# A change to a kernel

A Trainium2 kernel in raw Bass. Each change is traced through the code before it is run; then its result is given, and at the end why.

## The inputs

From the reference program:

~~~python
D_MODEL = 1024
BATCH = 1
SEQ = 256
DEPTH = 1
N_HEADS = 8
QK_NOPE_DIM = 64
QK_ROPE_DIM = 32
V_HEAD_DIM = 64
Q_LORA_RANK = 384
KV_LORA_RANK = 256
ROPE_BASE = 10000.0
Q_BLOCK = 128
QK_DIM = QK_NOPE_DIM + QK_ROPE_DIM
ATTN_WIDTH = N_HEADS * V_HEAD_DIM
CONV_CHANNELS = 512
CONV_KERNEL = 31
N_GROUPS = 4
EXPERTS_PER_GROUP = 8
TOP_K_IN_GROUP = 2
D_EXPERT = 128
EPS = 1e-6
SPLIT_POINTS = tuple(int(v) for v in np.cumsum([Q_LORA_RANK, KV_LORA_RANK, QK_ROPE_DIM, 2 * CONV_CHANNELS]))
IN_COLS = Q_LORA_RANK + KV_LORA_RANK + QK_ROPE_DIM + 2 * CONV_CHANNELS + 2 * D_MODEL
DEPTH_2 = 2
CHUNK = 64
N_MIXERS = 2
GDN_QK_HEADS = 8
GDN_V_HEADS = 16
GDN_HEAD_DIM = 128
GDN_QK_WIDTH = GDN_QK_HEADS * GDN_HEAD_DIM
GDN_V_WIDTH = GDN_V_HEADS * GDN_HEAD_DIM
GDN_CONV_CH = 2 * GDN_QK_WIDTH + GDN_V_WIDTH
GDN_IN_WIDTH = GDN_CONV_CH + GDN_V_WIDTH + 2 * GDN_V_HEADS
CONV_WIDTH = 4
FOX_HEADS = 16
FOX_HEAD_DIM = 64
FOX_WIDTH = FOX_HEADS * FOX_HEAD_DIM
def setup_inputs(seed=0):
    out = dict(first_inputs(seed))
    for name, value in second_inputs(seed + 1).items():
        if name != "x":
            out[name + "_2"] = value
    return out
def setup_inputs(seed=0):
    import zlib
    import numpy as np
    out = dict(_drawn_inputs(seed))
    spreads = {}
    factors = {'ada_b': 3.096,
     'norm1_g': 8.0,
     'norm2_g': 5.966,
     'q_norm_g': 8.0,
     'kv_norm_g': 8.0,
     'conv_b': 8.0,
     'conv_ln_g': 8.0,
     'conv_ln_b': 8.0,
     'router_group_b': 8.0,
     'router_expert_b': 8.0,
     'final_norm_g': 2.706,
     'ada_b_2': 3.192,
     'a_norm_w_2': 3.118,
     'b_qn_w_2': 8.0,
     'b_kn_w_2': 8.0,
     'b_f_bias_2': 27.64}
    for name, (base, spread) in spreads.items():
        noise = np.random.default_rng([zlib.crc32(name.encode()), seed]).standard_normal(out[name].shape)
        drawn = base * np.exp(spread * noise) if base else spread * noise
        out[name] = __import__('jax').numpy.asarray(drawn.astype(out[name].dtype))
    for name, factor in factors.items():
        out[name] = (out[name] * factor).astype(out[name].dtype)
    return out
~~~

## The kernel

This version passes the check below. Parts that the changes do not touch are left out, as marked.

~~~python
from contextlib import ExitStack
import numpy as np
import concourse.bass as bass
from concourse import mybir
F32 = mybir.dt.float32
F32R = mybir.dt.float32r
I32 = mybir.dt.int32
ALU = mybir.AluOpType
ACT = mybir.ActivationFunctionType
AXX = mybir.AxisListType.X
T = 256
D = 1024
EPS = 1e-6
RING = 20480
LATE = 8192
NLOAD = 8
BIG = 1.0e30
NEG = -3.0e38
CONSTS = ("ident", "ones", "blkU", "blk1", "triU", "sel0", "sel1", "big", "m0", "m1", "m2", "m3", "m4", "m5",
          "m0T", "fox", "perm")
CIDX = {n: i * 128 for i, n in enumerate(CONSTS)}
NCONST = 128 * len(CONSTS) + 1
VECS = [("c", 8), ("c_2", 8), ("ada_b", 48), ("ada_b_2", 48), ("norm1_g", 8), ("norm2_g", 8), ("q_norm_g", 3),
        ("kv_norm_g", 2), ("conv_w", 124), ("conv_b", 4), ("conv_ln_g", 4), ("conv_ln_b", 4), ("final_norm_g", 8),
        ("norm_w_2", 16), ("a_conv_w_2", 128), ("a_norm_w_2", 1), ("b_qn_w_2", 1), ("b_kn_w_2", 1),
        ("final_norm_w_2", 8), ("freq", 1)]
VIDX = {}
_n = 0
for _name, _k in VECS:
    VIDX[_name] = _n
    _n += _k
NVEC = _n
ROWS = [("router_group_b", 4), ("router_expert_b", 32), ("a_A_log_2", 16), ("a_dt_bias_2", 16), ("b_f_bias_2", 16)]
RIDX = {}
_n = 0
for _name, _k in ROWS:
    RIDX[_name] = _n
    _n += _k
NROW = _n
def chunks():
    out = []
    def add(name, src, rows, *cols):
        out.append((name, src, rows, cols))
    def ada(a, b):
        for j in range(a, b):
            add(f"ada{j}", "ada_w", (0, D), (512 * j, 512 * j + 512))
    def ada2(layer, a, b):
        for j in range(a, b):
            add(f"ada2_{layer}_{j}", f"ada_w_2.{layer}", (0, D), (512 * j, 512 * j + 512))
    ada(0, 4)
    add("cv0", "w_in", (0, D), (672, 928), (1184, 1440))
    add("cv1", "w_in", (0, D), (928, 1184), (1440, 1696))
    add("in0", "w_in", (0, D), (0, 512))
    add("in1", "w_in", (0, D), (512, 672))
    add("gt0", "w_in", (0, D), (1696, 2208))
    add("uq", "w_uq", (0, 384), (0, 768))
    add("ukv", "w_ukv", (0, 256), (0, 1024))
    for j in range(6):
        ada(4 + j, 5 + j)
        if j % 2 and j < 6:
            add(f"gt{j // 2 + 1}", "w_in", (0, D), (1696 + 512 * (j // 2 + 1), 2208 + 512 * (j // 2 + 1)))
    add("wo", "w_o_attn", (0, 512), (0, 1024))
    add("wco", "w_conv_out", (0, 512), (0, 1024))
    add("wout0", "w_out", (0, D), (0, 512))
    add("wout1", "w_out", (0, D), (512, 1024))
    rest = [(0, j) for j in range(10, 12)] + [(1, j) for j in range(12)]
    for e in range(32):
        add(f"ex{e}", f"expert.{e}", None, (0, 3072))
        if e == 0:
            add("rt", "router", (0, D), (0, 36))
        if e % 2 == 1 and rest:
            layer, j = rest.pop(0)
            if layer == 0:
                ada(j, j + 1)
            else:
                ada2(j // 6, j % 6, j % 6 + 1)
    def halves(name, src, c0, c1):
        for x, c in (("a", c0), ("b", c1)):
            add(name + x, src, (0, D), (c, c + 256))
    for g in range(4):
        halves(f"gqk{g}", "a_w_in_2", 256 * g, 1024 + 256 * g)
        if g == 0:
            add("ba", "a_w_in_2", (0, D), (6144, 6176))
        halves(f"gv{g}", "a_w_in_2", 2048 + 512 * g, 2304 + 512 * g)
        halves(f"gz{g}", "a_w_in_2", 4096 + 512 * g, 4352 + 512 * g)
    for i in range(8):
        add(f"ao{i}", "a_w_out_2", (256 * i, 256 * i + 256), (0, 1024))
    for g in range(4):
        halves(f"fqk{g}", "b_w_in_2", 256 * g, 1024 + 256 * g)
        if g == 0:
            add("ff", "b_w_in_2", (0, D), (4096, 4112))
        halves(f"fvz{g}", "b_w_in_2", 2048 + 256 * g, 3072 + 256 * g)
    for i in range(4):
        add(f"bo{i}", "b_w_out_2", (256 * i, 256 * i + 256), (0, 1024))
    return out
def sizes():
    at, out = 0, {}
    for name, _, rows, cols in chunks():
        n = sum(b - a for a, b in cols) * ((rows[1] - rows[0]) // 128 if rows else 1)
        out[name] = (at, n)
        at += 128 * n
    return out, at
class Work:
    def __init__(self, nc, ctx):
        self.nc, self.ctx = nc, ctx
        self.q = {e: [] for e in ("pe", "act", "dve", "pool", "sp")}
        self.sem = {}
        self.count = {}
        self.seen = {e: {} for e in self.q}
    def counter(self, key):
        if key not in self.sem:
            self.sem[key] = self.ctx.enter_context(self.nc.semaphore(f"s_{key}"))
            self.count[key] = 0
        return self.sem[key]
    def put(self, eng, waits, fn, key=None, by=1):
        key = key or eng
        sem = self.counter(key)
        need = {}
        stack = [waits]
        while stack:
            w = stack.pop()
            if w is None:
                continue
            if isinstance(w, list):
                stack.extend(w)
            else:
                need[w[0]] = max(need.get(w[0], 0), w[1])
        ws = []
        for k, v in need.items():
            if k == "pe" and eng == "pe":
                continue
            if self.seen[eng].get(k, 0) < v:
                self.seen[eng][k] = v
                ws.append((self.sem[k], v))
        self.count[key] += by
        self.q[eng].append((ws, fn, sem, by))
        return (key, self.count[key])
    def now(self, *engs):
        return [(e, self.count[e]) for e in engs if self.count.get(e)]
    def run(self, eng, e):
        for ws, fn, sem, by in self.q[eng]:
            for s, v in ws:
                e.wait_ge(s, v)
            fn(e).then_inc(sem, by)
def build_program(nc, ins, out):
    ctx = ExitStack()
    with ctx:
        W = Work(nc, ctx)
        for k in ("pe", "act", "dve", "pool"):
            W.counter(k)
        def sb(name, shape, dt=F32):
            return ctx.enter_context(nc.sbuf_tensor(name, shape, dt))
        cst = sb("cst", [128, NCONST])
        vec = sb("vec", [128, NVEC])
        row = sb("row", [128, NROW])
        xT = sb("xT", [128, 8, T])
        hT = sb("hT", [128, 8, T])
        adaT = sb("adaT", [128, 48])
        ada2T = sb("ada2T", [128, 48])
        cact = sb("cact", [128, 16])
        modA = sb("modA", [128, 8])
        rstd = sb("rstd", [128, 2, T])
        small = sb("small", [128, 1024])
        tmpb = sb("tmpb", [128, 512])
        tmpc = sb("tmpc", [128, 512])
        sqn = sb("sqn", [128, 512])
        with ExitStack() as part:
            ring = part.enter_context(nc.sbuf_tensor("ring", [128, RING], F32))
        sb("ring_start", [128, LATE])
        xH2 = sb("xH2", [128, 8, T], F32R)
        xL2 = sb("xL2", [128, 8, T], F32R)
        wH2 = sb("wH2", [128, 2, 2048], F32R)
        wL2 = sb("wL2", [128, 2, 2048], F32R)
        with ExitStack() as part:
            def sb1(name, shape, dt=F32):
                return part.enter_context(nc.sbuf_tensor(name, shape, dt))
            arena = sb1("arena", [128, 17408])
            St = sb1("St", [128, 4, 4, 128])
            vnw = sb1("vnw", [128, 2, 4, 128])
            Ein = sb1("Ein", [128, 4, 2, 128])
            sz = sb1("sz", [128, 4, 256])
        with ExitStack() as part:
            sb1("below", [128, 3072])
            hidH = sb1("hidH", [128, 2, T], F32R)
            xH = sb1("xH", [128, 8, T], F32R)
            upH = sb1("upH", [128, 2, 2048], F32R)
            upL = sb1("upL", [128, 2, 2048], F32R)
            dnH = sb1("dnH", [128, 2, 1024], F32R)
            dnL = sb1("dnL", [128, 2, 1024], F32R)
            xL = sb1("xL", [128, 8, T], F32R)
            hidL = sb1("hidL", [128, 2, T], F32R)
            cTH = sb1("cTH", [32, T], F32R)
            cTL = sb1("cTL", [32, T], F32R)
            eyeR = sb1("eyeR", [32, 32], F32R)
        accs = [sz[:, 2 * i:2 * i + 2, :].rearrange("p i n -> p (i n)") for i in range(2)]
        banks = [ctx.enter_context(nc.psum_tensor(f"bank{i}", [128, 512], F32)) for i in range(8)]
        def C(name, p=128, n=128):
            return cst[0:p, CIDX[name]:CIDX[name] + n]
        def vcol(name, j=0, n=1):
            return vec[:, VIDX[name] + j:VIDX[name] + j + n]
        def tt(eng, o, a, b, op, w):
            return W.put(eng, w, lambda e: e.tensor_tensor(o, a, b, op))
        def stt(o, a, s, b, op0, op1, w):
            return W.put("dve", w, lambda e: e.scalar_tensor_tensor(o, a, s, b, op0, op1))
        def ts(eng, o, a, s1, s2, op0, op1, w):
            if op1 is None:
                return W.put(eng, w, lambda e: e.tensor_scalar(o, a, s1, None, op0))
            return W.put(eng, w, lambda e: e.tensor_scalar(o, a, s1, s2, op0, op1))
        def act(o, a, func, w, scale=1.0, bias=0.0, accum=None):
            if accum is not None:
                return W.put("act", w, lambda e: e.activation(o, a, func, scale=scale, bias=bias, accum_out=accum))
            return W.put("act", w, lambda e: e.activation(o, a, func, scale=scale, bias=bias))
        def cp(eng, o, a, w):
            if eng == "act":
                return W.put("act", w, lambda e: e.activation(o, a, ACT.Copy))
            return W.put(eng, w, lambda e: e.tensor_copy(o, a))
        def red(o, a, op, w):
            return W.put("dve", w, lambda e: e.tensor_reduce(o, a, AXX, op))
        def rcp(o, a, w):
            return W.put("dve", w, lambda e: e.reciprocal(o, a))
        def mms(lst, w):
            def fn(e):
                last = None
                for o, l, r, s, p in lst:
                    last = e.matmul(o, l, r, start=s, stop=p, skip_group_check=True)
                return last
            return W.put("pe", w, fn)
        def trs(lst, w):
            def fn(e):
                last = None
                for o, a in lst:
                    n = a.shape[0]
                    last = e.transpose(o, a, cst[0:n, CIDX["ident"]:CIDX["ident"] + n])
                return last
            return W.put("pe", w, fn)
        free = [(i, []) for i in range(8)]
        def take():
            i, w = free.pop(0)
            return i, w
        def give(i, *toks):
            free.append((i, list(toks)))
        place, total = sizes()
        order = [c[0] for c in chunks()]
        loaded = {}
        released = {}
        state = {"n": 0}
        spot, at = {}, 0
        for name in order:
            k = place[name][1]
            if at + k > (LATE if order.index(name) >= order.index("gqk0a") else RING):
                at = 0
            spot[name] = (at, at + k)
            at += k
        def before(n):
            lo, hi = spot[order[n]]
            out_ = [order[n - NLOAD]] if n >= NLOAD else []
            for m in range(n - 1, max(-1, n - 40), -1):
                a0, a1 = spot[order[m]]
                if a0 < hi and lo < a1:
                    out_.append(order[m])
                    if a0 <= lo:
                        break
            return out_
        def issue():
            n = state["n"]
            name = order[n]
            off, k = place[name]
            dst = ring[:, spot[name][0]:spot[name][1]]
            src = ins["wts"][off:off + 128 * k].rearrange("(p n) -> p n", n=k)
            loaded[name] = W.put("sp", [released[m] for m in before(n)], lambda e: e.dma_start(dst, src),
                                 key=f"ld{n % NLOAD}", by=16)
            state["n"] = n + 1
        def fill(upto=10 ** 6):
            while state["n"] < min(len(order), upto) and all(m in released for m in before(state["n"])):
                issue()
        def chunk(name, kt):
            fill()
            assert name in loaded, name
            ap = ring[:, spot[name][0]:spot[name][1]].rearrange("p (k n) -> p k n", k=kt)
            return ap, loaded[name]
        def done(name, tok):
            released[name] = tok
            fill()
        t_vec = W.put("sp", [], lambda e: e.dma_start(vec[:, :], ins["vec"]), key="lvec", by=16)
        posb = small[:, 0:256].bitcast(I32)
        posc = small[:, 256:258].bitcast(I32)
        t_pos = W.put("act", [], lambda e: e.dma_start(posb, ins["pos"].broadcast_to([128, T])), key="lpos", by=16)
        t_posc = W.put("act", [], lambda e: e.dma_start(posc, ins["posc"]), key="lposc", by=16)
        fill(2)
        t_cst = W.put("sp", [], lambda e: e.dma_start(cst[:, :], ins["cst"]), key="lcst", by=16)
        t_x = W.put("sp", [], lambda e: e.dma_start(xT[:, :, :], ins["xT"]), key="lx", by=16)
        t_row = W.put("act", [], lambda e: e.dma_start(row[:, :], ins["row"].broadcast_to([128, NROW])), key="lrow", by=16)
        fill()
        def silu_c():
            a = act(cact[:, 0:8], vcol("c", 0, 8), ACT.Silu, [t_vec])
            return act(cact[:, 8:16], vcol("c_2", 0, 8), ACT.Silu, [t_vec, a])
        t_c = silu_c()
        acc_free = [None, None]
        closes = [[], []]
        def close_ada(stage=None):
            for i in ((0, 1) if stage is None else (stage,)):
                while closes[i]:
                    closes[i].pop(0)()
        acc_n = [0]
        def ada_gen(name, dst, bias, c0, out):
            ap, tl = chunk(name, 8)
            s = acc_n[0] % 2
            acc_n[0] += 1
            acc = accs[s]
            for k in range(8):
                if k == 2:
                    close_ada(0)
                if k == 6:
                    close_ada(1)
                w_ = [tl, t_c, acc_free[s]]
                if k == 0:
                    t = ts("dve", acc, ap[:, 0, :], cact[:, c0:c0 + 1], None, ALU.mult, None, w_)
                else:
                    t = stt(acc, ap[:, k, :], cact[:, c0 + k:c0 + k + 1], acc, ALU.mult, ALU.add, [t])
                if k % 2 and k < 7:
                    yield
            done(name, t)
            def columns():
                b, wb = take()
                t2 = mms([(banks[b][:, n:n + 1], acc[:, 128 * n:128 * n + 128], C("ones", 128, 1), True, True)
                          for n in range(4)], [t, wb, t_cst])
                acc_free[s] = t2
                def close():
                    t3 = tt("dve", dst, banks[b][:, 0:4], bias, ALU.add, [t2, t_vec])
                    give(b, t3)
                    out.append(t3)
                closes[1].append(close)
            closes[0].append(columns)
            yield
        def ada1(j, out):
            return ada_gen(f"ada{j}", adaT[:, 4 * j:4 * j + 4], vcol("ada_b", 4 * j, 4), 0, out)
        def ada2(i, out):
            return ada_gen(f"ada2_{i // 6}_{i % 6}", ada2T[:, 4 * i:4 * i + 4], vcol("ada_b_2", 4 * i, 4), 8, out)
        def stat(sq, n, width, w, lhs=None):
            b, wb = take()
            l = C("ones") if lhs is None else lhs
            t = mms([(banks[b][:, 0:width], l, sq(i), i == 0, i == n - 1) for i in range(n)], [wb, t_cst] + w)
            return b, t
        def root(o, p, scale, w):
            t = act(o, p, ACT.Ln, w, scale=scale, bias=epsc)
            return t, act(o, o, ACT.Exp, [t], scale=-0.5)
        epsc = cst[:, NCONST - 1:NCONST]
        class Stats:
            def __init__(self, gcol=None, at=0, w=None):
                self.g, self.w = gcol, w
                self.sq = arena[:, at:at + 2048].rearrange("p (k t) -> p k t", k=8)
                self.b, self.wb = take()
                self.pend, self.n, self.last = [], 0, None
                self.free = {}
            def square(self, k, w):
                t = [act(self.sq[:, k % 4, :], xT[:, k, :], ACT.Square, [w, self.free.get(k % 4), t_sq[0], self.w])]
                if self.g is not None:
                    t.append(act(self.sq[:, 4 + k % 4, :], xT[:, k, :], ACT.Square, [w], scale=self.g(k)))
                self.pend.append((k, t))
            def mm(self):
                k, t = self.pend.pop(0)
                p = banks[self.b]
                n = self.n
                lst = [(p[:, 0:256], C("ones"), self.sq[:, k % 4, :], n == 0, n == 7)]
                if self.g is not None:
                    lst.append((p[:, 256:512], C("ones"), self.sq[:, 4 + k % 4, :], False, n == 7))
                self.last = mms(lst, [t, self.wb, t_cst])
                self.free[k % 4] = self.last
                self.n += 1
            def run(self, gen, lag=2):
                for _ in gen:
                    while len(self.pend) > lag:
                        self.mm()
                while self.pend:
                    self.mm()
                assert self.n == 8
        t_sq = [None]
        def modulate(r, A, B, w, wfree, o, wx):
            out_t = []
            for k in range(8):
                t3 = stt(o[:, k, :], xT[:, k, :], A(k), r, ALU.mult, ALU.mult, [w, wfree, wx[k]])
                if B is not None:
                    t3 = act(o[:, k, :], o[:, k, :], ACT.Identity, [t3], bias=B(k))
                out_t.append(t3)
            return out_t
        def modulate2(r, A, B, w, wfree, wx, oh, ol, wo):
            out_h, out_x = [], []
            for k in range(8):
                y = stt(hT[:, k, :], xT[:, k, :], A(k), r, ALU.mult, ALU.mult, [w, wfree, wx[k]])
                a = act(oh[:, k, :], hT[:, k, :], ACT.Identity, [y, wo], bias=B(k))
                l = stt(ol[:, k, :], hT[:, k, :], B(k), oh[:, k, :].bitcast(F32), ALU.add, ALU.subtract, [a, wo])
                out_x.append(l)
                out_h.append(ts("pool", hT[:, k, :], hT[:, k, :], B(k), None, ALU.add, None, [l]))
            return out_h, out_x
        def norm_mod2(S_, A, B, wx, wA, wfree, oh, ol, wo):
            t1, t2 = root(rstd[:, 0, :], banks[S_.b][:, 0:T], 1.0 / D, [S_.last, wfree])
            give(S_.b, t1)
            t_sq[0] = S_.last
            return modulate2(rstd[:, 0, :], A, B, [t2, wA], wfree, wx, oh, ol, wo)
        def norm_mod(S_, A, B, wx, wA, wfree, o=None):
            o = hT if o is None else o
            t1, t2 = root(rstd[:, 0, :], banks[S_.b][:, 0:T], 1.0 / D, [S_.last, wfree])
            give(S_.b, t1)
            t_sq[0] = S_.last
            return modulate(rstd[:, 0, :], A, B, [t2, wA], wfree, o, wx)
        def tile_mm(p, lhs, rhs, kt, w, each_k=None):
            if each_k is None:
                return mms([(p, lhs(k), rhs(k), k == 0, k == kt - 1) for k in range(kt)], w)
            for k in range(kt):
                t = mms([(p, lhs(k), rhs(k), k == 0, k == kt - 1)], [w, each_k[k]])
            return t
        def linear(name, kt, rhs, wr, tiles, sink, rows=128, each_k=None):
            ap, tl = chunk(name, kt)
            n = 0
            while n < len(tiles):
                b, wb = take()
                toks = []
                for s in range(min(2, len(tiles) - n)):
                    c0 = tiles[n + s]
                    p = banks[b][0:rows, 256 * s:256 * s + 256]
                    t = tile_mm(p, lambda k: ap[:, k, c0:c0 + rows], rhs, kt, [tl, wb] + wr, each_k)
                    each_k = None
                    if n + s == len(tiles) - 1:
                        done(name, t)
                    toks.append((n + s, p, t))
                    yield
                done_t = [toks[-1][2]]
                for j, p, _ in toks:
                    done_t = [sink(j, p, done_t), toks[-1][2]]
                give(b, *done_t)
                n += len(toks)
        def each(gen):
            for _ in gen:
                pass
        def weave(main, *others):
            acc = [0.0] * len(others)
            for n_ in main:
                for i, (g, r) in enumerate(others):
                    acc[i] += r * (1 if n_ is None else n_)
                    while acc[i] >= 1:
                        acc[i] -= 1
                        next(g, None)
        H = lambda k: hT[:, k, :]
        def high(o, x, w):
            return act(o, x, ACT.Copy, w)
        def low(eng, o, x, h, w):
            return tt(eng, o, x, h.bitcast(F32), ALU.subtract, w)
        def three(p, wh_, wl_, xh, xl, start, stop):
            return [(p, wh_, xh, start, False), (p, wl_, xh, False, False), (p, wh_, xl, False, stop)]
        late = [n for n in order[order.index("gqk0a"):] if n not in ("ba", "ff")]
        split, used = {}, {}
        late_w = []
        def splitter():
            for i, name in enumerate(late):
                ap, tl_ = chunk(name, 1)
                split[name] = []
                w = [used[late[i - 2]]] if i >= 2 else late_w
                for q in range(4):
                    c = slice(512 * q, 512 * q + 512)
                    if name[0] in "fab" and q == 0:
                        a = cp("dve", wH2[:, i % 2, c], ap[:, 0, c], [tl_, w])
                    else:
                        a = high(wH2[:, i % 2, c], ap[:, 0, c], [tl_, w])
                    eng = "dve" if (q == 3 and name[0] == "f") or (q % 2 and name[0] in "ab") or (q == 3 and i < 2) else "pool"
                    split[name].append(low(eng, wL2[:, i % 2, c], ap[:, 0, c], wH2[:, i % 2, c], [a]))
                    if q == 3:
                        done(name, list(split[name]))
                    yield
        spg = splitter()
        def ahead(name, n):
            i = late.index(name) + 1
            for _ in range(n):
                if i < len(late) and len(split.get(late[i], ())) < 4:
                    next(spg)
        def parts(name, kt):
            while len(split.get(name, ())) < 4:
                next(spg)
            s_ = late.index(name) % 2
            v = lambda x: x[:, s_, :].rearrange("p (k n) -> p k n", k=kt)
            return v(wH2), v(wL2), split[name]
        def split_x(src, w, engs=("dve", "pool"), at=0):
            out_ = []
            for k in range(src.shape[1]):
                wk = [w[k] if isinstance(w, list) and len(w) == src.shape[1] else w, x_free]
                a = high(xH2[:, at + k, :], src[:, k, :], wk)
                out_.append(low(engs[k % 2], xL2[:, at + k, :], src[:, k, :], xH2[:, at + k, :], [a]))
            return out_
# ... lines 488 to 557 left out
        def chain(*gens):
            for g_ in gens:
                yield from g_
        def partial(name, kts, src, w, yb, first, last, sink=None):
            ap, tl = chunk(name, len(kts))
            for n in range(8):
                p = banks[yb[n // 2][0]][:, 256 * (n % 2):256 * (n % 2) + 256]
                t = mms([(p, ap[:, i, 128 * n:128 * n + 128], src(k), first and i == 0 and n % 2 == 0,
                          last and i == len(kts) - 1) for i, k in enumerate(kts)], [tl, w, yb[n // 2][1]])
                if n == 7:
                    done(name, t)
                if last and n % 2:
                    a = sink(n - 1, banks[yb[n // 2][0]][:, 0:256], t)
                    give(yb[n // 2][0], sink(n, p, [t, a]))
                yield
        A = arena
# ... lines 574 to 597 left out
        MAGIC = 12582912.0
        C1, C2, C3 = 6.28125, 0.0019350051879882812, 3.01991604e-07
        ang2 = hT[64:96, 1, :]
        def reduced(shift, o, w):
            r = hT[64:96, 2, :]
            t = ts("dve", kk_, ang, 1.0 / (2 * np.pi), shift / (2 * np.pi), ALU.mult, ALU.add, w)
            t = ts("dve", kk_, kk_, MAGIC, None, ALU.add, None, [t])
            t = ts("dve", kk_, kk_, -MAGIC, None, ALU.add, None, [t])
            t = stt(r, kk_, -C1, ang, ALU.mult, ALU.add, [t])
            t = stt(r, kk_, -C2, r, ALU.mult, ALU.add, [t])
            t = stt(r, kk_, -C3, r, ALU.mult, ALU.add, [t])
            t = ts("dve", r, r, float(shift), 3.1415925, ALU.add, ALU.min, [t])
            t = ts("dve", r, r, -3.1415925, None, ALU.max, None, [t])
            return act(o, r, ACT.Sin, [t])
# ... lines 612 to 629 left out
        tmk = [cp("pool", m1k[:, q, :], gat[:, q, :], [tmk, W.now("pe")]) for q in range(2)]
        tz = W.put("pool", [], lambda e: e.memset(ub[:, :, 0:30], 0.0))
        tu = {}
        def conv_in(half):
# ... lines 634 to 664 left out
        def conv():
            for k in range(31):
                for n in range(4):
                    wcol = vcol("conv_w", 31 * n + k)
                    src = ub[:, n, k:k + 256]
                    if k == 0:
                        tconv[n] = ts("dve", cacc[:, n, :], src, wcol, vcol("conv_b", n), ALU.mult, ALU.add, [tu[n], tz])
                    else:
                        tconv[n] = stt(cacc[:, n, :], src, wcol, cacc[:, n, :], ALU.mult, ALU.add, [tconv[n]])
                yield
# ... lines 675 to 678 left out
        def taps(n):
            for _ in range(n):
                next(gc_, None)
        tl = {}
        def sink_in0(j, p, t):
            dst = qlat[:, j, :] if j < 3 else kvl[:, 0, :]
            tl[j] = cp("act" if j % 2 else "dve", dst, p, [t])
            return tl[j]
        for _ in linear("in0", 8, H, [th], [0, 128, 256, 384], sink_in0):
            taps(2)
        def sink_in1(j, p, t):
            if j == 0:
                tl[4] = cp("dve", kvl[:, 1, :], p, [t])
                return tl[4]
            tl[5] = cp("act", krp[0:96, :], p[0:96, :], [t])
            return tl[5]
# ... lines 695 to 704 left out
        def gates():
            for j in range(4):
                def sink(i, p, t, j=j):
                    tg[4 * j + i] = cp("dve" if i % 2 else "act", gat[:, 4 * j + i, :], p, [t, t_lat[0]])
                    return tg[4 * j + i]
                yield from linear(f"gt{j}", 8, H, [th], [0, 128, 256, 384], sink)
# ... lines 711 to 772 left out
        t3 = tt("dve", krp[64:96, :], krp[64:96, :], sc3[64:96, 0, :], ALU.add, [t1, t2])
        tkr = W.put("pool", [t3], lambda e: e.tensor_copy(
            kT[64:96, :, :], krp[64:96, :].rearrange("p (o t) -> p o t", o=1).broadcast_to([32, 8, 256])))
        prev = [t3]
# ... lines 777 to 794 left out
        def attention1(h):
# ... lines 796 to 804 left out
            for q in range(2):
                o, i0, i1, ac = s_[:, q, :], banks[b][:, 256 * q:256 * q + 256], m1k[:, q, :], st[:, q:q + 1]
                m.append(W.put("dve", [t, old("e"), tmk, W1], lambda e, o=o, i0=i0, i1=i1, ac=ac: e.tensor_tensor_reduce(
                    o, i0, i1, SC1, NEG, ALU.add, ALU.max, ac)))
            give(b, *m)
# ... lines 810 to 859 left out
        def sink_wo(j, p, t):
            y1[j] = tt("dve", gat[:, j, :], p, gat[:, j, :], ALU.mult, [t, tgs])
            return y1[j]
        each(linear("wo", 4, lambda k: oT1[:, k, :], [[to1[h] for h in range(8)]], [128 * i for i in range(8)], sink_wo))
        y2 = {}
        def sink_wco(j, p, t):
            a = tt("dve", gat[:, 8 + j, :], p, gat[:, 8 + j, :], ALU.mult, [t, tgs])
            y2[j] = tt("pool", yc[:, j, :], gat[:, j, :], gat[:, 8 + j, :], ALU.add, [a, y1[j], wy])
            return a
# ... lines 869 to 872 left out
        def add_x(col, tg_):
            def sink_at(base):
                def sink(j, p, t):
                    n = base + j
                    tx[n] = stt(xT[:, n, :], p, col(n), xT[:, n, :], ALU.mult, ALU.add, [t, tg_, tx.get(n)])
                    if stats:
                        stats[0].square(n, tx[n])
                    return tx[n]
                return sink
            return sink_at
# ... lines 883 to 885 left out
        def split_up(e):
            ap, tl_ = chunk(f"ex{e}", 1)
            a = high(upH[:, e % 2, :], ap[:, 0, 0:2048], [tl_, t_up.get(e - 2), w_w])
            tsu[e] = [low("pool", upL[:, e % 2, 1024 * i:1024 * i + 1024], ap[:, 0, 1024 * i:1024 * i + 1024],
                          upH[:, e % 2, 1024 * i:1024 * i + 1024], [a]) for i in range(2)]
        def split_down(e):
            ap, tl_ = chunk(f"ex{e}", 1)
            a = high(dnH[:, e % 2, :], ap[:, 0, 2048:3072], [tl_, t_dn.get(e - 2), w_w])
            tsd[e] = low("dve", dnL[:, e % 2, :], ap[:, 0, 2048:3072], dnH[:, e % 2, :], [a])
            done(f"ex{e}", [tsu[e], tsd[e]])
# ... lines 896 to 910 left out
        def up_mm(e, each_k=None):
            gl_ = upL[:, e % 2, :].rearrange("p (w k n) -> p w k n", w=2, k=8)
            gh_ = upH[:, e % 2, :].rearrange("p (w k n) -> p w k n", w=2, k=8)
            b, wb = take()
            for w_ in range(2):
                p = banks[b][:, 256 * w_:256 * w_ + 256]
                for k in range(8):
                    t = mms(three(p, gh_[:, w_, k, :], gl_[:, w_, k, :], xH[:, k, :], xL[:, k, :], k == 0, k == 7),
                            [tsu[e][w_], wb, txs[k]])
            t_up[e] = t
            return b, t
# ... lines 922 to 936 left out
        def down(e):
            lst = []
            for n in range(8):
                lst += three(banks[yb[n // 2][0]][:, 256 * (n % 2):256 * (n % 2) + 256], dnH[:, e % 2, 128 * n:128 * n + 128],
                             dnL[:, e % 2, 128 * n:128 * n + 128], hidH[:, e % 2, :], hidL[:, e % 2, :],
                             e == 0 and n % 2 == 0, e == 31)
            t = mms(lst, [thid[e], tsd[e], [w for _, w in yb] if e == 0 else None])
            hidr[e % 2] = t_dn[e] = t
            return t
# ... lines 946 to 948 left out
                for w_ in range(2):
                    sl = slice(1024 * w_ + 128 * k, 1024 * w_ + 128 * k + 128)
                    t = mms(three(banks[bs[e][0]][:, 256 * w_:256 * w_ + 256], upH[:, e, sl], upL[:, e, sl], xH[:, k, :],
                                  xL[:, k, :], k == 0 and w_ == 0, k == 7), [tsu[e], bs[e][1], txs[k]])
                t_up[e] = t
        pend = {e: (bs[e][0], t) for e in range(2)}
        split_down(0)
        ap, tlr = chunk("rt", 8)
        b, wb = take()
        lst = [(banks[b][:, 36 * q:36 * q + 36], hT[:, k, 128 * q:128 * q + 128], ap[:, k, :], k == 0, k == 7)
               for q in range(2) for k in range(8)]
        t = mms(lst, [tlr, wb, th])
        done("rt", t)
        split_up(2)
        split_down(1)
        pend[2] = up_mm(2)
        R = small
        wR = W.now("act", "pool")
        lg = R[:, 0:72].rearrange("p (q n) -> p q n", q=2)
        tb = tt("dve", lg, banks[b][:, 0:72].rearrange("p (q n) -> p q n", q=2),
                row[:, 0:36].rearrange("p (o n) -> p o n", o=1).broadcast_to([128, 2, 36]), ALU.add, [t, t_row, wR])
        give(b, tb)
        def bc(ap_, n):
            return ap_.rearrange("p (q o) -> p q o", o=1).broadcast_to([128, 2, n])
        rp = {"at": 72}
        def rt(n):
            a = R[:, rp["at"]:rp["at"] + 2 * n]
            rp["at"] += 2 * n
            return a if n == 1 else a.rearrange("p (q n) -> p q n", q=2)
        gl = lg[:, :, 0:4]
        g_mx, g_d, g_e, g_s, g_v, g_oh, g_ix, g_mi = rt(1), rt(4), rt(4), rt(1), rt(1), rt(4), rt(4), rt(1)
        iota = cst[:, CIDX["perm"] + 100:CIDX["perm"] + 108].rearrange("p (o n) -> p o n", o=1)
        def first_max(x, n, m, oh, ix, mi, w):
            t = tt("dve", oh, x, bc(m, n), ALU.is_equal, w)
            t = stt(ix, oh, -16.0, iota[:, :, 0:n].broadcast_to([128, 2, n]), ALU.mult, ALU.add, [t])
            t = red(mi, ix, ALU.min, [t])
            return tt("dve", oh, ix, bc(mi, n), ALU.is_equal, [t])
        t = red(g_mx, gl, ALU.max, [tb])
        t1 = tt("dve", g_d, gl, bc(g_mx, 4), ALU.subtract, [t])
        t1 = act(g_e, g_d, ACT.Exp, [t1])
        t1 = red(g_s, g_e, ALU.add, [t1])
        t1 = rcp(g_v, g_s, [t1])
        t2 = first_max(gl, 4, g_mx, g_oh, g_ix, g_mi, [t])
        pr_ = rt(32)
        es, e_mx, e_d, e_e, e_s, e_r = rt(8), rt(1), rt(8), rt(8), rt(1), rt(1)
        pp, v1, o1, ix, mi, pm, v2, o2, vs, vr, wg, fac, cmb = (rt(8), rt(1), rt(8), rt(8), rt(1), rt(8), rt(1), rt(8), rt(1),
                                                               rt(1), rt(8), rt(1), rt(32))
        for q in range(2):
            t3 = tt("dve", pr_[:, q, :].rearrange("p (g e) -> p g e", g=4), lg[:, q, 4:36].rearrange("p (g e) -> p g e", g=4),
                    g_oh[:, q, :].rearrange("p (g o) -> p g o", o=1).broadcast_to([128, 4, 8]), ALU.mult, [t2, tb])
            t2 = t3
            t4 = red(es[:, q, :].rearrange("p (e o) -> p e o", o=1), pr_[:, q, :].rearrange("p (g e) -> p e g", g=4), ALU.add, [t3])
        t = red(e_mx, es, ALU.max, [t4])
        t = tt("dve", e_d, es, bc(e_mx, 8), ALU.subtract, [t])
        t = act(e_e, e_d, ACT.Exp, [t])
        t = red(e_s, e_e, ALU.add, [t])
        t = rcp(e_r, e_s, [t])
        t = tt("dve", pp, e_e, bc(e_r, 8), ALU.mult, [t])
        t = red(v1, pp, ALU.max, [t])
        t = first_max(pp, 8, v1, o1, ix, mi, [t])
        t = stt(pm, o1, -4.0, pp, ALU.mult, ALU.add, [t])
        t = red(v2, pm, ALU.max, [t])
        t = first_max(pm, 8, v2, o2, ix, mi, [t])
        t = tt("dve", o1, o1, o2, ALU.add, [t])
        t = tt("dve", vs, v1, v2, ALU.add, [t])
        t = rcp(vr, vs, [t])
        t = tt("dve", fac, vr, g_v, ALU.mult, [t, t1])
        t = tt("dve", wg, pp, o1, ALU.mult, [t])
        t = tt("dve", wg, wg, bc(fac, 8), ALU.mult, [t])
        for q in range(2):
            t = tt("dve", cmb[:, q, :].rearrange("p (g e) -> p g e", g=4),
                   g_oh[:, q, :].rearrange("p (g o) -> p g o", o=1).broadcast_to([128, 4, 8]),
                   wg[:, q, :].rearrange("p (o e) -> p o e", o=1).broadcast_to([128, 4, 8]), ALU.mult, [t])
        b, wb = take()
        t = trs([(banks[b][0:32, 128 * q:128 * q + 128], cmb[:, q, :]) for q in range(2)], [wb, t])
        tcT = cp("dve", cT, banks[b][0:32, 0:256], [t])
        give(b, tcT)
        a = high(cTH[:, :], cT, [tcT, te])
        tcTs.append(low("dve", cTL[:, :], cT, cTH[:, :], [a]))
        thid.clear()
        for e in range(2):
            up_post(e, pend.pop(e))
        yb = [take() for _ in range(4)]
        ta2, tag = [], []
        gad = chain(*[ada1(j, tag) for j in range(10, 12)], *[ada2(i, ta2) for i in range(12)])
        for _ in range(2):
            next(gad, None)
        down(0)
        up_post(2, pend.pop(2))
        split_up(3)
        split_down(2)
        down(1)
        for e in range(3, 32):
            for _ in range(2):
                next(gad, None)
            if e < 31:
                split_up(e + 1)
            up_post(e, up_mm(e))
            down(e - 1)
            split_down(e)
        each(gad)
        close_ada()
        late_w += [released[m] for m in order[order.index("gqk0a") - 12:order.index("gqk0a")]]
        for _ in range(8):
            next(spg)
        t = down(31)
        F1 = Stats(lambda k: vcol("final_norm_g", k))
        for n in range(8):
            tx[n] = stt(xT[:, n, :], banks[yb[n // 2][0]][:, 256 * (n % 2):256 * (n % 2) + 256], adaT[:, 40 + n:41 + n],
                        xT[:, n, :], ALU.mult, ALU.add, [t, tag, tx[n]])
            if n % 2:
                give(yb[n // 2][0], tx[n])
            F1.square(n, tx[n])
            if n:
                F1.mm()
        F1.mm()
        t = ts("dve", modA[:, :], ada2T[:, 8:16], 1.0, None, ALU.add, None, [ta2, W.now("dve")])
        t = tt("dve", modA[:, :], modA[:, :], vcol("norm_w_2", 0, 8), ALU.mult, [t])
        tA = tt("dve", modA[:, :], modA[:, :], vcol("final_norm_g", 0, 8), ALU.mult, [t])
        wn = W.now("pe", "dve", "act")
        r1_, r2_ = rstd[:, 0, :], rstd[:, 1, :]
        t1, t2 = root(r1_, banks[F1.b][:, 0:T], 1.0 / D, [F1.last, wn])
        t3 = tt("dve", r2_, r1_, r1_, ALU.mult, [t2, wn])
        t3 = tt("dve", r2_, r2_, banks[F1.b][:, 256:512], ALU.mult, [t3])
        give(F1.b, t1, t3)
        t_sq[0] = F1.last
        t4, t5 = root(r2_, r2_, 1.0 / D, [t3])
        t6 = tt("dve", r2_, r2_, r1_, ALU.mult, [t5])
        th, txs = modulate2(r2_, lambda k: modA[:, k:k + 1], lambda k: ada2T[:, k:k + 1], [t6, tA, ta2], wn,
                            [tx[k] for k in range(8)], xH2, xL2, late_w)
        tx = dict(enumerate(modulate(r1_, lambda k: vcol("final_norm_g", k), None, [t2], th, xT, [tx[k] for k in range(8)])))
        S = small
        wS = W.now("pe", "act", "pool", "dve")
        def s2(i):
            return S[:, 32 * i:32 * i + 32]
        def s3_(i):
            return s2(i).rearrange("p (q h) -> p q h", q=2)
        beta, gx, gm, gcs, gcol, egl, beg, bhf = s3_(0), s3_(1), s3_(2), s3_(3), s3_(4), s3_(5), s3_(6), s3_(7)
        glx = S[:, 256:320]
        gcT = S[0:16, 320:576]
        def decays():
            ap, tlb = chunk("ba", 8)
            b, wb = take()
            t = mms([(banks[b][:, 32 * q:32 * q + 32], hT[:, k, 128 * q:128 * q + 128], ap[:, k, :], k == 0, k == 7)
                     for q in range(2) for k in range(8)], [tlb, wb, th])
            done("ba", t)
            yield
            ps = banks[b][:, 0:64].rearrange("p (q n) -> p q n", q=2)
            t1 = act(beta, ps[:, :, 0:16], ACT.Exp, [t, wS], scale=-1.0)
            t2 = tt("dve", gx, ps[:, :, 16:32], row[:, RIDX["a_dt_bias_2"]:RIDX["a_dt_bias_2"] + 16]
                    .rearrange("p (o n) -> p o n", o=1).broadcast_to([128, 2, 16]), ALU.add, [t, t1, wS])
            give(b, t2)
            t1 = ts("dve", beta, beta, 1.0, None, ALU.add, None, [t1])
            t_beta = rcp(beta, beta, [t1])
            t3 = stt(gm, gx, -1.0, gx, ALU.mult, ALU.min, [t2])
            t3 = act(gm, gm, ACT.Exp, [t3])
            t3 = act(gm, gm, ACT.Ln, [t3], bias=1.0)
            t3 = stt(gx, gx, 0.0, gm, ALU.max, ALU.add, [t3])
            eA = S[:, 576:592]
            t4 = act(eA, row[:, RIDX["a_A_log_2"]:RIDX["a_A_log_2"] + 16], ACT.Exp, [t_row, wS])
            t3 = stt(gx, gx, -1.0, eA.rearrange("p (o n) -> p o n", o=1).broadcast_to([128, 2, 16]), ALU.mult, ALU.mult, [t3, t4])
            yield
            b, wb = take()
            lst = []
            for i, n in enumerate(("blkU", "blk1", "sel0", "sel1")):
                lst.append((banks[b][:, 32 * i:32 * i + 32], C(n), s2(1), True, True))
            t = mms(lst, [wb, t3])
            t5 = cp("dve", gcs, banks[b][:, 0:32].rearrange("p (q h) -> p q h", q=2), [t, wS])
            t6 = tt("dve", egl, banks[b][:, 32:64].rearrange("p (q h) -> p q h", q=2), gcs, ALU.subtract, [t5])
            t7 = act(glx, banks[b][:, 64:128], ACT.Exp, [t6, wS])
            give(b, t6, t7)
            t_glx = t7
            t_egl = act(egl, egl, ACT.Exp, [t6])
            t8 = act(gcol, gcs, ACT.Exp, [t5])
            t_beg = tt("dve", beg, gcol, beta, ALU.mult, [t8, t_beta])
            t_bhf = ts("dve", bhf, beta, 0.5, None, ALU.mult, None, [t_beta])
            yield
            b, wb = take()
            t = trs([(banks[b][0:16, 128 * q:128 * q + 128], gcs[:, q, :]) for q in range(2)], [wb, t5])
            t_gcT = cp("dve", gcT, banks[b][0:16, 0:256], [t])
            give(b, t_gcT)
            t_gc = t5
            dec.update(beta=t_beta, glx=t_glx, egl=t_egl, beg=t_beg, bhf=t_bhf, gcT=t_gcT, gc=t_gc)
            yield
        dec = {}
        og = A[:, 0:4096].rearrange("p (k t) -> p k t", k=16)
        qks = [A[:, o:o + 1024].rearrange("p (k t) -> p k t", k=4) for o in (4096, 7168)]
        vz = A[:, 5120:7168].rearrange("p (k t) -> p k t", k=8)
        vbt = A[:, 8192:9216].rearrange("p (i q n) -> p i q n", i=4, q=2)
        kbg = A[:, 9216:10240].rearrange("p (i q n) -> p i q n", i=4, q=2)
        kdc = A[:, 10240:11264].rearrange("p (i q n) -> p i q n", i=4, q=2)
        qdc = A[:, 11264:12288].rearrange("p (i t) -> p i t", i=4)
        Lh = A[:, 12288:13312].rearrange("p (i q n) -> p i q n", i=4, q=2)
        Lt = A[:, 13312:14336].rearrange("p (i q n) -> p i q n", i=4, q=2)
        At = A[:, 14336:15360].rearrange("p (i q n) -> p i q n", i=4, q=2)
        Bt = A[:, 15360:16384].rearrange("p (i q n) -> p i q n", i=4, q=2)
        aT = A[:, 16384:17408].rearrange("p (i q n) -> p i q n", i=4, q=2)
        raw = {}
        w_g0 = W.now("pe", "dve", "act", "pool")
        last_use = {("qk", -2): w_g0, ("qk", -1): w_g0, "vz": w_g0}
        sqn_free = [None]
        def conv4(dst, p, tile, t, wfree):
            wc = lambda k: vcol("a_conv_w_2", 4 * tile + k)
            a = act(dst, p, ACT.Copy, [t, wfree], scale=wc(3))
            for k in (2, 1, 0):
                s = 3 - k
                a = stt(dst[:, s:256], p[:, 0:256 - s], wc(k), dst[:, s:256], ALU.mult, ALU.add, [a])
            return a
        def sigmoid(o, x, w):
            t = act(o, x, ACT.Exp, w, scale=-1.0)
            t = act(o, o, ACT.Ln, [t], bias=1.0)
            return act(o, o, ACT.Exp, [t], scale=-1.0)
        def project(g):
            tok = {}
            qk = qks[g % 2]
            def fin(dst, a, key):
                i = tok.setdefault("count", 0)
                tok["count"] += 1
                tb_ = tmpc[:, 256 * (i % 2):256 * (i % 2) + 256]
                th_ = sigmoid(tb_, dst, [a, tok.get(("f", i - 2)), tok0.get(i % 2)])
                r = stt(dst, tb_, 2.0, dst, ALU.mult, ALU.mult, [th_])
                tok[("f", i)] = r
                tok0[i % 2] = r
                tok[key] = r
                return r
            def sink_qk(j, p, t):
                tile = (2 * g + j) if j < 2 else (8 + 2 * g + j - 2)
                a = conv4(qk[:, j, :], p, tile, t, last_use[("qk", g - 2)])
                fin(qk[:, j, :], a, ("qk", j))
                return a
            def sink_v(j, p, t):
                a = conv4(vz[:, j, :], p, 16 + 4 * g + j, t, last_use["vz"])
                fin(vz[:, j, :], a, ("v", j))
                return a
            def sink_z(j, p, t):
                a = cp("act", vz[:, 4 + j, :], p, [t, last_use["vz"]])
                fin(vz[:, 4 + j, :], a, ("z", j))
                return a
            yield from linear3(f"gqk{g}", txs, sink_qk, first=g == 0)
            gv = linear3(f"gv{g}", txs, sink_v)
            next(gv)
# ... lines 1190 to 1426 left out
        def out_proj(name, src, groups, toks, y_, first, last, sink=None):
            for n_, g in enumerate(groups):
                at_ = 4 * (g % 2)
                if g - 2 in xread:
                    x_free[:] = [xread[g - 2]]
                tt_ = split_x(src[:, 4 * g:4 * g + 4, :], toks(g), at=at_)
                for i in range(2):
                    yield from partial3(f"{name}{2 * g + i}", [at_ + 2 * i, at_ + 2 * i + 1], tt_, y_,
                                        first and n_ == 0 and i == 0, last and g == groups[-1] and i == 1, sink)
                xread[g] = W.now("pe")
# ... lines 1437 to 1499 left out
        def fproj(g):
            X = fsets[g % 2]
            wf = ftok.get(("end", g - 2), w_f0)
            tk = {}
            def sink(j, p, t):
                tk[j] = cp("act" if j % 2 else "dve", X["qk"][:, j, :], p, [t, wf])
                return tk[j]
# ... lines 1507 to 1566 left out
        def fhead(h):
            g, i = h // 4, h % 4
            X, tk = fsets[g % 2], ftok[g]
            if True:
# ... lines 1571 to 1587 left out
                for q, (a0, a1) in enumerate(((0, 128), (128, 384))):
                    o_, i0, i1, ac = Sb[n][:, a0:a1], banks[b][:, a0:a1], Cb[n][:, a0:a1], st[:, q:q + 1]
                    m.append(W.put("dve", [t, c1, c2, c3, hist("e"), w_f0], lambda e, o_=o_, i0=i0, i1=i1, ac=ac:
                                   e.tensor_tensor_reduce(o_, i0, i1, 1.0, NEG, ALU.add, ALU.max, ac)))
                ftok[("s", h)] = m
# ... lines 1593 to 1638 left out
        tf = norm_mod(stats.pop(), lambda k: vcol("final_norm_w_2", k), None, [tx[k] for k in range(8)], [t_vec],
                      W.now("pe", "pool", "dve", "act"), o=hT)
        to = W.put("sp", [tf], lambda e: e.dma_start(out, hT[:, :, :]), key="out", by=16)
        block = ctx.enter_context(nc.Block())
        @block.sync
        def _(e):
            W.run("sp", e)
            e.wait_ge(W.sem["out"], 16)
        @block.tensor
        def _(e):
            W.run("pe", e)
        @block.scalar
        def _(e):
            W.run("act", e)
        @block.vector
        def _(e):
            W.run("dve", e)
        @block.gpsimd
        def _(e):
            W.run("pool", e)
# ... lines 1659 to 1689 left out
    def cols(x):
        return x.reshape(-1, 128).T
# ... lines 1692 to 1708 left out
    def tiled(w):
        return w.reshape(-1, 128, w.shape[1]).transpose(1, 0, 2)
# ... lines 1711 to 1730 left out
def kernel(**inputs):
    import concourse.bacc as _bacc
    from concourse.bass_utils import run_bass_kernel_spmd as _run
    nc = _bacc.Bacc("TRN2", target_bir_lowering=False, num_devices=1)
    arrays = layout(inputs)
    ins = {n: nc.dram_tensor(f"in_{n}", x.shape, mybir.dt.from_np(x.dtype), kind="ExternalInput").ap()
           for n, x in arrays.items()}
    out = nc.dram_tensor("out_0", (128, 8, T), F32, kind="ExternalOutput").ap()
    build_program(nc, ins, out)
    r = _run(nc, [{f"in_{n}": x for n, x in arrays.items()}], core_ids=[0])
    y = r.results[0]["out_0"]
    return np.ascontiguousarray(y.transpose(1, 0, 2).reshape(D, T).T)[None]
~~~

## The check

Each version is built for the chip and then run in the instruction-level simulator with its race detector on. The run must end, and the outputs must be finite and agree with the reference within bounds. A version can fail by a data race, a semaphore race, a deadlock, NaN or inf, wrong values, a read of memory that it has not written, or a refusal by the build. The simulator fills memory that was never written with NaN and refuses most reads of bytes that still belong to an earlier tile.

## Change 1, to the kernel above

~~~diff
--- before.py
+++ after.py
@@ -344,6 +344,8 @@
         def root(o, p, scale, w):
             t = act(o, p, ACT.Ln, w, scale=scale, bias=epsc)
             return t, act(o, o, ACT.Exp, [t], scale=-0.5)
+        def exp_ln():
+            W.put("act", [], lambda e: e.preload_act_table_set("natural_log_exp_and_others"))
         epsc = cst[:, NCONST - 1:NCONST]
         class Stats:
             def __init__(self, gcol=None, at=0, w=None):
@@ -1066,6 +1068,7 @@
         t = tt("dve", modA[:, :], modA[:, :], vcol("norm_w_2", 0, 8), ALU.mult, [t])
         tA = tt("dve", modA[:, :], modA[:, :], vcol("final_norm_g", 0, 8), ALU.mult, [t])
         wn = W.now("pe", "dve", "act")
+        exp_ln()
         r1_, r2_ = rstd[:, 0, :], rstd[:, 1, :]
         t1, t2 = root(r1_, banks[F1.b][:, 0:T], 1.0 / D, [F1.last, wn])
         t3 = tt("dve", r2_, r1_, r1_, ALU.mult, [t2, wn])
~~~

### Trace

1. Hunk one adds a helper `exp_ln()` that calls `W.put("act", [], lambda e: e.preload_act_table_set("natural_log_exp_and_others"))`. It touches the `act` semaphore (plus 1) and the ScalarE activation tables. Hunk two calls it once, after `wn = W.now("pe", "dve", "act")` and before the `root` on `banks[F1.b]`. No buffer, bank, shape or index is changed.

2. Counting. `put` with `key=None` takes `key = "act"`, `by = 1`, empty waits, so `ws = []`. `self.count["act"]` goes from some value N to N+1, and `run` does `fn(e).then_inc(sem, by)`. Every later act token comes from the same counter, so later tokens all move up by one together. `wn` was taken before the call, so it holds N; the table load gets N+1; the Ln in `root` gets N+2; the Exp gets N+3. Constants hard-coded against the act count do not appear in the printed lines, since all waits on act there use returned tokens or `W.now`.

3. Does the lambda return something that has `then_inc`? The lambda returns the value of `e.preload_act_table_set(...)`. If that method returned None, or did not exist on the engine, the build would stop with a Python error. The printed kernel has no other use of the name. The Trainium skill does not say what the builder method is; it says that a table load is a real ScalarE instruction whose operand selects a set, and that "natural_log_exp_and_others" is a shipped set (the page "ScalarE: Activation LUTs"). The string matches that set name exactly. The return value and argument type remain open.

4. Is the increment ordered with its neighbours on act? A later wait for act at N+2 means that Ln has finished. ScalarE's queue is strict FIFO. The danger would be a load completing out of place: if N+1 could fire before act instruction N completes, a consumer waiting for N would be released early. Consumers of N: the last act instructions before the call are the F1 squares, `act(self.sq[:, k % 4, :], ...)` and the g-scaled one for k = 7, with tokens N-1 and N. The PE waits on them in `F1.mm()`, whose list holds t, so PE waits act >= N.

5. Follow that for k = 7. The second square writes `sq[:, 7, :]` (4 + 7 % 4 = 7) and should give N. PE waits act >= N, with all N increments before it. If the load were handled by the sequencer alone and fired its increment while the square is in flight, the count could reach N with the last square unfinished: N-1 finished plus one from the load. The PSUM page warns of exactly this for a `nop`, whose increment fires on dispatch. The load, however, is described as a real ACT-engine instruction, which runs on the engine with a drain of about 1380 ns. As an engine instruction in a strict FIFO queue its update fires on completion, after the square. That closes the suspicion for the load proper.

6. Does the load disturb an activation in flight? The square before it uses `ACT.Square`. Square is a 1-ULP function of the cheap sort; a running square is ahead in FIFO, and the load drains. Following functions: `root` runs `ACT.Ln` then `ACT.Exp`, both in that named set. The second `root` on `r2_` uses the same pair. `modulate2` uses `ACT.Identity`, a filler in every set.

7. Could a wrong set stay active later? After the call come `decays` with Exp and Ln, the `sigmoid` with Exp and Ln, and Copy. The Silu and Sin uses are in the first layer, traced before the call. The gelu or other functions in left-out lines cannot be seen. The skill states that a pass puts a load before every activation that needs one, so a missing function brings its own load. Greedy choice by that pass can at most repeat a load.

8. Does the added instruction need waits? It reads and writes no SBUF or PSUM. `W.seen["act"]` is unchanged since `need` is empty, so the waits of the Ln (`F1.last`, `wn`) are still emitted. Semaphore deadlock: the load waits for nothing, and no instruction waits for a token that is never reached, because the count is consistent.

9. Does the new count expose a semaphore race on `wn`? `wn` holds act = N; waits by dve and pool on N are met by increments 1..N in FIFO order, then N+1 passes it. All increments of the act semaphore come from the act queue alone (`key` for DMAs is separate: `lpos`, `lposc`, `lrow`). One engine, ordered increments.

10. Weighing. Values, memory and ordering are unchanged on the printed lines. The riskiest new thing is the builder call: its existence, its acceptance of the set name, and a return value that takes `then_inc`. The method name names an intent exactly, the set name is a real one, and the engine is the right one. The increment ordering is closed by ScalarE's strict FIFO and the load being an engine instruction. The forecast is a pass, with the residual risk in the build.

Verdict before the run: it passes the check (chance of passing: 77 in 100).

### Result

The version failed with a semaphore race.

~~~text
SemaphoreRace: Activation (I-8125) increments semaphore 101:s_act from 273 to 274 and is not ordered after PE (I-3588)'s wait for it >= 267, which can be met by Activation (I-8111) (incremented it to 266), Activation (I-8112) (incremented it to 267) and also by Activation (I-8111) (incremented it to 266) and this update: on hardware the wait may pass after either.
~~~

## Trying a fix

The load issued by `exp_ln()` is I-8125: `F1` makes sixteen squares before it, so 273 to 274 is its update, and 266 and 267 are the squares of k = 4, for which the PE's `mm()` waits (>= 267). Act's last waits before the load, for square k = 7, cover only the PE's product of k = 3. The load has `[]` for waits, so it is not ordered after the PE's wait for 267, and the check does not order it after I-8112's increment either. I-8111 plus the load can satisfy that wait before the second square is finished. Step 5 met this case but closed it by FIFO completion. The line at fault is the `W.put("act", [], ...)` in `exp_ln`. Its update must leave the counter that consumers use; a separate key does so without delaying the load.

~~~diff
--- before.py
+++ after.py
@@ -346,5 +346,5 @@
             return t, act(o, o, ACT.Exp, [t], scale=-0.5)
         def exp_ln():
-            W.put("act", [], lambda e: e.preload_act_table_set("natural_log_exp_and_others"))
+            W.put("act", [], lambda e: e.preload_act_table_set("natural_log_exp_and_others"), key="table")
         epsc = cst[:, NCONST - 1:NCONST]
         class Stats:
~~~

The load stays on ScalarE at the same place but increments `s_table`, which nothing waits on. `s_act` again receives exactly the updates of the passing kernel, so Ln takes 274 and no act wait can be met by the load. One semaphore is added. The remaining risks are that limit, an objection to a never-awaited update, or a fault in the table load that this race hid; all look small. Chance of passing: 88 in 100.

The patched version passed the check.

The pass confirms that `s_act` is safe once the load counts on `s_table`; the patched version was not run on a chip. The patch cures the fault and adds no order: the load keeps its place and its empty waits. The sentence that its update "must leave the counter" was too strict: by the rule below, a wait in `exp_ln` for the earlier act increments would also have made the update safe. What it gives up is that a `W.now("act")` taken after the load and before the next activation covers the load, which no printed line needs. The printed code has no second preload to mend.

## Why change 1 failed

For a wait for at least a count, an increment that the wait did not count is safe if it is ordered after the wait or after the counted increments. The check grants the load neither. Before the change, the printed entries that increment `s_act` were activations, and the check reported no race among their increments.

For the chip the evidence disagrees: the Trainium skill's page "ScalarE: Activation LUTs" calls the table load a real ScalarE instruction, and its PSUM page says that engine-attached updates fire on completion in a strict FIFO queue. Whether this builder call keeps its increment on the engine's completion is not shown.

The trace in hindsight. Step 5 went wrong. It described the very hazard, an increment that fires "while the square is in flight", then closed it with "As an engine instruction in a strict FIFO queue its update fires on completion, after the square." That carried a rule about the chip's table load over to an unexamined builder call and to the checker's model. Step 9 leaned on the same assumption in "One engine, ordered increments", and step 10 left the residual risk only in the build.

Step 8 asked whether the instruction needs waits and looked only at memory and deadlock, not at the increment it adds to a shared counter. Nothing consumed the token, so the increment could leave that counter, as it does in the patched version.

Step 5 also looked only at `k = 7`, although an earlier product may still be waiting when the load is issued. Step 9 named pool among the waiters on `wn`; in the printed code `wn` reaches act and dve, while pool waits on the dve token `l`.

To carry over. When an instruction is added whose increment goes to a counter that other engines wait on, check for each such wait that does not count it that the increment is ordered after the wait or after the increments that the wait counts, under the checker's model as well as the chip's; if nothing consumes its token, ask what the increment exposes.
